# Finer start-up pipeline for the first weight units: smaller load chunks, a split load of the third weight tile, fewer warm-up matmuls and a reordered vector stream

A Trainium2 kernel in raw Bass, reviewed for correctness before it was run.

## The reference

~~~python
import jax, jax.numpy as jnp
from jax import lax
import numpy as np
D_MODEL = 2048
BATCH = 1
SEQ = 256
DEPTH = 1
DEC_BATCH = 8
DEC_SEQ = 8
PAST_LEN = 2048
PAGE_SIZE = 128
MIX_WIDTH = D_MODEL
POOL_WIDTH = MIX_WIDTH // 2
POOL_WINDOWS = (2, 4, 8, 16)
POOL_GROUPS = len(POOL_WINDOWS)
POOL_GROUP_DIM = POOL_WIDTH // POOL_GROUPS
POOL_CACHE = max(POOL_WINDOWS) - 1
HG_WIDTH = MIX_WIDTH - POOL_WIDTH
HG_HEAD_DIM = 128
HG_HEADS = HG_WIDTH // HG_HEAD_DIM
CHUNK = 16
D_FF = ((8 * D_MODEL // 3 + 255) // 256) * 256
IN_COLS = POOL_WIDTH + 4 * HG_WIDTH
EPS = 1e-6
kernel_name = "hybrid_pool_hgrn2_decode_step"
def rms_norm(x, g):
    x32 = x.astype(jnp.float32)
    y = x32 * lax.rsqrt(jnp.mean(x32 * x32, axis=-1, keepdims=True) + EPS)
    return (y * g.astype(jnp.float32)).astype(x.dtype)
def pool_mix(u, prev, pos0, w_pool, pool_scale):
    B, T, _ = u.shape
    full = jnp.concatenate([prev.astype(u.dtype), u], axis=1)
    cs = jnp.cumsum(full.astype(jnp.float32), axis=1)
    cs = jnp.concatenate([jnp.zeros((B, 1, POOL_WIDTH), jnp.float32), cs], axis=1)
    end = cs[:, POOL_CACHE + 1:]
    pos = pos0 + jnp.arange(T)
    means = []
    for gi, w in enumerate(POOL_WINDOWS):
        sl = slice(gi * POOL_GROUP_DIM, (gi + 1) * POOL_GROUP_DIM)
        start = cs[:, POOL_CACHE + 1 - w:POOL_CACHE + 1 - w + T, sl]
        cnt = jnp.minimum(pos + 1, w).astype(jnp.float32)[None, :, None]
        means.append((end[..., sl] - start) / cnt)
    pooled = jnp.concatenate(means, axis=-1) - u.astype(jnp.float32)
    pooled = pooled.reshape(B, T, POOL_GROUPS, POOL_GROUP_DIM)
    out = jnp.einsum('btgc,gcd->btgd', pooled, w_pool.astype(jnp.float32))
    out = out.reshape(B, T, POOL_WIDTH) * pool_scale.astype(jnp.float32)
    return out.astype(u.dtype), full[:, -POOL_CACHE:]
def hgrn2_recurrence(q, k, v, logf, S0):
    B, T, H, K = q.shape
    V = v.shape[-1]
    pad = (-T) % CHUNK
    n = (T + pad) // CHUNK
    def prep(a):
        a = jnp.pad(a.astype(jnp.float32), ((0, 0), (0, pad), (0, 0), (0, 0)))
        return a.reshape(B, n, CHUNK, H, a.shape[-1]).transpose(1, 0, 3, 2, 4)
    qs, ks, vs, gs = prep(q), prep(k), prep(v), prep(logf)
    causal = jnp.tril(jnp.ones((CHUNK, CHUNK), bool))[:, :, None]
    def step(S, inp):
        qc, kc, vc, gc = inp
        b = jnp.cumsum(gc, axis=2)
        diff = b[:, :, :, None, :] - b[:, :, None, :, :]
        decay = jnp.exp(jnp.where(causal, diff, -jnp.inf))
        scores = jnp.einsum('bhtk,bhsk,bhtsk->bhts', qc, kc, decay)
        o = (jnp.einsum('bhts,bhsv->bhtv', scores, vc)
             + jnp.einsum('bhtk,bhkv->bhtv', qc * jnp.exp(b), S))
        b_last = b[:, :, -1:, :]
        S = (jnp.exp(b_last[:, :, 0, :])[..., None] * S
             + jnp.einsum('bhsk,bhsv->bhkv', kc * jnp.exp(b_last - b), vc))
        return S, o
    S, o = lax.scan(step, S0.astype(jnp.float32), (qs, ks, vs, gs))
    o = o.transpose(1, 0, 3, 2, 4).reshape(B, n * CHUNK, H, V)[:, :T]
    return o, S
def run_group(x, pool_prev, S_prev, pos0, lbs, norm1, w_in, w_pool, pool_scale,
              hg_norm, w_o, norm2, w_gate, w_up, w_down, norm_f):
    B, T, _ = x.shape
    pools, states = [], []
    for l in range(DEPTH):
        h = rms_norm(x, norm1[l])
        z = h @ w_in[l]
        u, q, f, i, g = jnp.split(
            z, [POOL_WIDTH, POOL_WIDTH + HG_WIDTH, POOL_WIDTH + 2 * HG_WIDTH,
                POOL_WIDTH + 3 * HG_WIDTH], axis=-1)
        pool_out, pool_new = pool_mix(u, pool_prev[l], pos0, w_pool[l], pool_scale[l])
        lb = lbs[l]
        forget = lb + (1.0 - lb) * jax.nn.sigmoid(f.astype(jnp.float32))
        logf = jnp.log(forget)
        k_in = 1.0 - forget
        q_f = jax.nn.silu(q.astype(jnp.float32))
        heads = lambda a: a.reshape(B, T, HG_HEADS, HG_HEAD_DIM)
        o, S_new = hgrn2_recurrence(heads(q_f), heads(k_in), heads(i), heads(logf), S_prev[l])
        o = o * lax.rsqrt(jnp.mean(o * o, axis=-1, keepdims=True) + EPS)
        o = o * hg_norm[l].astype(jnp.float32).reshape(HG_HEADS, HG_HEAD_DIM)
        o = o.reshape(B, T, HG_WIDTH) * jax.nn.silu(g.astype(jnp.float32))
        mix = jnp.concatenate([pool_out, o.astype(x.dtype)], axis=-1) @ w_o[l]
        x = x + mix
        h2 = rms_norm(x, norm2[l])
        x = x + (jax.nn.silu(h2 @ w_gate[l]) * (h2 @ w_up[l])) @ w_down[l]
        pools.append(pool_new)
        states.append(S_new.astype(S_prev.dtype))
    return rms_norm(x, norm_f), jnp.stack(pools), jnp.stack(states)
def setup_inputs(seed: int = 0) -> dict:
    key = jax.random.key(seed)
    ks = jax.random.split(key, 20)
    nrm = lambda k, s, sc: jax.random.normal(k, s, jnp.float32) * sc
    return {
        "x_prompt": nrm(ks[0], (BATCH, SEQ, D_MODEL), 1.0),
        "x_sample": nrm(ks[1], (DEC_BATCH, DEC_SEQ, D_MODEL), 1.0),
        "cache_pool": nrm(ks[2], (DEPTH, DEC_BATCH, POOL_CACHE, POOL_WIDTH), 1.0),
        "state_hgrn": nrm(ks[3], (DEPTH, DEC_BATCH, HG_HEADS, HG_HEAD_DIM, HG_HEAD_DIM), 0.3),
        "lb_param": nrm(ks[4], (DEPTH + 1, HG_WIDTH), 0.1),
        "norm1": 1.0 + nrm(ks[5], (DEPTH, D_MODEL), 0.02),
        "w_in": nrm(ks[6], (DEPTH, D_MODEL, IN_COLS), D_MODEL ** -0.5),
        "w_pool": nrm(ks[7], (DEPTH, POOL_GROUPS, POOL_GROUP_DIM, POOL_GROUP_DIM), POOL_GROUP_DIM ** -0.5),
        "pool_scale": 1.0 + nrm(ks[8], (DEPTH, POOL_WIDTH), 0.02),
        "hg_norm": 1.0 + nrm(ks[9], (DEPTH, HG_WIDTH), 0.02),
        "w_o": nrm(ks[10], (DEPTH, MIX_WIDTH, D_MODEL), MIX_WIDTH ** -0.5),
        "norm2": 1.0 + nrm(ks[11], (DEPTH, D_MODEL), 0.02),
        "w_gate": nrm(ks[12], (DEPTH, D_MODEL, D_FF), D_MODEL ** -0.5),
        "w_up": nrm(ks[13], (DEPTH, D_MODEL, D_FF), D_MODEL ** -0.5),
        "w_down": nrm(ks[14], (DEPTH, D_FF, D_MODEL), D_FF ** -0.5),
        "norm_f": 1.0 + nrm(ks[15], (D_MODEL,), 0.02),
    }
def reference(x_prompt, x_sample, cache_pool, state_hgrn, lb_param, norm1, w_in, w_pool,
              pool_scale, hg_norm, w_o, norm2, w_gate, w_up, w_down, norm_f):
    lbs = jnp.cumsum(jax.nn.softmax(lb_param.astype(jnp.float32), axis=0), axis=0)
    weights = (norm1, w_in, w_pool, pool_scale, hg_norm, w_o, norm2, w_gate, w_up, w_down, norm_f)
    pool_zero = jnp.zeros((DEPTH, BATCH, POOL_CACHE, POOL_WIDTH), x_prompt.dtype)
    state_zero = jnp.zeros((DEPTH, BATCH, HG_HEADS, HG_HEAD_DIM, HG_HEAD_DIM), state_hgrn.dtype)
    y_prompt, pool_state_prompt, hgrn_state_prompt = run_group(
        x_prompt, pool_zero, state_zero, 0, lbs, *weights)
    y_sample, pool_state_sample, hgrn_state_sample = run_group(
        x_sample, cache_pool, state_hgrn, PAST_LEN, lbs, *weights)
    return (y_prompt, y_sample, pool_state_prompt, hgrn_state_prompt, pool_state_sample, hgrn_state_sample)
_drawn_inputs = setup_inputs
def setup_inputs(seed=0):
    import zlib
    import numpy as np
    out = dict(_drawn_inputs(seed))
    spreads = {}
    factors = {'pool_scale': 5.481, 'hg_norm': 7.692, 'norm2': 4.665, 'norm_f': 2.739}
    for name, (base, spread) in spreads.items():
        noise = np.random.default_rng([zlib.crc32(name.encode()), seed]).standard_normal(out[name].shape)
        drawn = base * np.exp(spread * noise) if base else spread * noise
        out[name] = __import__('jax').numpy.asarray(drawn.astype(out[name].dtype))
    for name, factor in factors.items():
        out[name] = (out[name] * factor).astype(out[name].dtype)
    return out
~~~

## The kernel before

This version passed the check below.

Parts that the change does not touch are left out, as marked.

~~~python
from contextlib import ExitStack
import concourse.bass as bass
from concourse import mybir
F32 = mybir.dt.float32
F32R = mybir.dt.float32r
BF16 = mybir.dt.bfloat16
U32 = mybir.dt.uint32
ALU = mybir.AluOpType
ACT = mybir.ActivationFunctionType
MUL, ADD, SUB = ALU.mult, ALU.add, ALU.subtract
P = 128
D = 2048
KD = D // P
HD = D // 2
TP, NB, TS = 256, 8, 8
NS = NB * TS
HB, HS = NB // 2, NS // 2
N = TP + NS
CH = 128
NC = TP // CH
PW = 1024
WINDOWS = (2, 4, 8, 16)
NG = len(WINDOWS)
GC = PW // NG
CACHE = max(WINDOWS) - 1
HEADS = 8
FF = 5632
KF = FF // P
BLOCKS = 4
KB = KF // BLOCKS
EPS = 1e-6
LP, LS = 7, 3
PARAMS = (("norm1", KD), ("norm2", KD), ("norm_f", KD), ("lb_param", 2 * HEADS),
          ("pool_scale", PW // P), ("hg_norm", HEADS))
C_ID = 0
C_AI = C_ID + P
C_MP = C_AI + P
C_MS = C_MP + LP * P
C_BM = C_MS + LS * (NS // 2)
C_IC = C_BM + NB // 2
C_END = C_IC + NG * 16
U0 = 0
H0 = PW // P
O0 = H0 + 4 * HEADS
QSTEP = 32
F0 = O0 + KD
PER_BLOCK = 2 * KB + KD
PUTS = LP + LS + 2
# ... lines 49 to 67 left out
def hybrid_kernel(nc, cache_pool, state_hgrn, w_in, w_pool, w_o, w_gate, w_up, w_down,
                  consts, x_turned, w_first_two, w_first_pool, params,
                  y_turned, pool_prompt, hgrn_prompt, pool_sample, hgrn_sample):
    def by_rows(w):
# ... lines 72 to 75 left out
    with ctx:
        def keep(name, shape, dt=F32):
            return ctx.enter_context(nc.sbuf_tensor(name, shape, dt))
        def region(stack, tensors):
            return [stack.enter_context(nc.sbuf_tensor(n, s, d)) for n, s, d in tensors]
# ... lines 81 to 83 left out
        def sem(name):
            return ctx.enter_context(nc.semaphore(name))
        x1 = keep("x_res", [P, KD, N])
        a_hi = keep("a_hi", [P, KD, N], F32R)
        a_lo = keep("a_lo", [P, KD, N], F32R)
        raw = keep("w_raw", [P, 2, KD * P])
        whi = keep("w_hi", [P, 2, KD * P], F32R)
        wlo = keep("w_lo", [P, 2, KD * P], F32R)
# ... lines 92 to 114 left out
            yg, = region(st, [("yg", [P, KD, N], F32)])
        early = ExitStack()
        zf, = region(early, [("zf", [P, N], F32)])
        zq, ga = region(early, [(n, [P, N], F32) for n in ("zq", "ga")])
        tl = region(early, [(f"t{l}", [P, (N if l <= LS else TP) // 2 ** (l + 1), 4], F32) for l in range(LP + 1)])
        qr = region(early, [(f"qr{l}", [P, N if l <= LS else TP], F32) for l in range(LP + 1)])
        kx0, kp = region(early, [("kx0", [P, N], F32), ("kp", [P, TP], F32)])
        km = region(early, [(f"km{l}", [P, CH], F32) for l in range(LP)])
        ks = [kx0[:, TP:N]] + [t[:, :] for t in region(early, [(f"ks{l}", [P, NS], F32) for l in range(1, LS + 1)])]
        UW = CACHE + TP + NB * (CACHE + TS)
        uu, wa, wb, pooled, tails = passing([
            ("uu", [P, 2, 2, UW], F32), ("wa", [P, 2, UW], F32), ("wb", [P, 2, UW], F32), ("pooled", [P, 2, N], F32),
            ("tails", [P, 2, NS + CACHE], F32)])
        late = ExitStack()
        vv, = region(late, [("vv", [P, N], F32)])
        tm, qm = region(late, [("tm", [P, 3, P], F32), ("qm", [P, NB * QSTEP], F32)])
        vt, kt = region(late, [("vt", [P, 3, P], F32), ("kt", [P, 2, P], F32)])
        sc, scs = region(late, [("sc", [P, NC, CH], F32), ("scs", [P, P], F32)])
        s0, sn = region(late, [("s0", [P, NB, P], F32), ("sn", [P, NB, P], F32)])
        k3, v3 = region(late, [("k3", [P, 2, P], F32R), ("v3", [3 * HS, 2, P], F32R)])
        vm, = region(late, [("vm", [P, 2, HB, P], F32R)])
        s1, s2, dg = region(late, [("s1", [P, P], F32), ("s2", [P, P], F32), ("dg", [P, N], F32)])
        late.close()
        early.close()
        bank = [ctx.enter_context(nc.psum_tensor(f"bank{i}", [P, 512], F32)) for i in range(8)]
        zb, (SA, SB, SC, TV, TK, OT) = bank[:2], bank[2:]
        ident = cst[:, C_ID:C_ID + P]
        def pcol(name, i):
            at = 0
            for n, r in PARAMS:
                if n == name:
                    return par[:, bass.ds(i + at, 1)]
                at += r
        raw_loaded = [sem("raw_loaded0"), sem("raw_loaded1")]
        hi_ready, lo_ready, piece_used, unit_read = (sem(n) for n in ("hi_ready", "lo_ready", "piece_used", "unit_read"))
        ident_loaded, masks_loaded, par_loaded, wp_loaded, cache_loaded, s0_loaded = (
            sem(n) for n in ("ident_loaded", "masks_loaded", "par_loaded", "wp_loaded",
                             "cache_loaded", "s0_loaded"))
        x_loaded = [sem(f"x_loaded{chunk}") for chunk in range(6)]
        w_first = [sem(f"w_first{chunk}") for chunk in range(6)]
        first_hi, first_lo, w2_loaded, w3_loaded = (
            sem(n) for n in ("first_hi", "first_lo", "w2_loaded", "w3_loaded"))
        fill_done, lb_max, lb_exp, lb_ready = (
            sem(n) for n in ("fill_done", "lb_max", "lb_exp", "lb_ready"))
        dve_link, newton_step = sem("dve_link"), sem("newton_step")
        xsq_act, xsq_dve, first_kept, rms_sum, rms_mean, rms_std, stat_mm = (
            sem(n) for n in ("xsq_act", "xsq_dve", "first_kept", "rms_sum", "rms_mean", "rms_std", "stat_mm"))
        ahi_ready, alo_ready = (sem(n) for n in ("ahi_ready", "alo_ready"))
        t_ones, tails_ready, sc_zero, acc_zero, pad_zero, cache_tr, cache_in, win_step, win_ready, fix_ready, pooled_ready = (
            sem(n) for n in ("t_ones", "tails_ready", "sc_zero", "acc_zero", "pad_zero", "cache_tr", "cache_in", "win_step", "win_ready", "fix_ready",
                             "pooled_ready"))
        pool_mm, mp_hi_s, mp_lo_s, st_tr, st_copied, out_done = (
            sem(n) for n in ("pool_mm", "mp_hi_s", "mp_lo_s", "st_tr", "st_copied", "out_done"))
        zf_tanh, f_ready, prod_ready, q_ready, qr_ready, qm_ready, kx_ready, km_ready = (
            sem(n) for n in ("zf_tanh", "f_ready", "prod_ready", "q_ready", "qr_ready", "qm_ready", "kx_ready",
                             "km_ready"))
        v_tr, k_tr, vt_ready, kt_ready, vm_ready, sc_mm, sc_put, put_go = (
            sem(n) for n in ("v_tr", "k_tr", "vt_ready", "kt_ready", "vm_ready", "sc_mm", "sc_put", "put_go"))
        v3_hi, v3_lo, k3_lo = (sem(n) for n in ("v3_hi", "v3_lo", "k3_lo"))
        st_mm, s1_ready, s2_ready, s2_stored, sdec_ready, sn_mm, sn_ready, sn_stored = (
            sem(n) for n in ("st_mm", "s1_ready", "s2_ready", "s2_stored", "sdec_ready", "sn_mm", "sn_ready", "sn_stored"))
        o_mm, o_squared, o_std, o_rec, o_scaled, o_back = (
            sem(n) for n in ("o_mm", "o_squared", "o_std", "o_rec", "o_scaled", "o_back"))
        g_act, gated, gm_hi, gm_lo, oss_fill, qm_zero = (
            sem(n) for n in ("g_act", "gated", "gm_hi", "gm_lo", "oss_fill", "qm_zero"))
        x1_sq, x1_acc, h2_hi, h2_lo = (sem(n) for n in ("x1_sq", "x1_acc", "h2_hi", "h2_lo"))
        ffn_mean, gate_act, hid_ready, hid_hi, hid_lo = (
            sem(n) for n in ("ffn_mean", "gate_act", "hid_ready", "hid_hi", "hid_lo"))
        yg_ready, x2_sq, x2_acc, last_sq, y_mean, y_scaled, y_diag, y_spread = (
            sem(n) for n in ("yg_ready", "x2_sq", "x2_acc", "last_sq", "y_mean", "y_scaled", "y_diag", "y_spread"))
        block = ctx.enter_context(nc.Block())
        def after(eng, semaphore, value):
            if not isinstance(value, int) or value > 0:
                eng.wait_ge(semaphore, value)
        HALF = ((0, 8), (8, 16))
        def first_raw(chunk):
            both = raw[:, :, :].rearrange("p s x -> p (s x)")[:, 2 * CHUNKS[chunk][0] * P:2 * CHUNKS[chunk][1] * P]
            return both.rearrange("p (k u c) -> p k u c", u=2, c=P)
        def side_by_side(w, chunk):
            return w[:, :, CHUNKS[chunk][0] * P:CHUNKS[chunk][1] * P].rearrange("p u (k c) -> p k u c", c=P)
        CHUNKS = ((0, 2), (2, 4), (4, 6), (6, 8), (8, 12), (12, 16))
        BEHIND = (1, 3, 5, 7, 11)
        HALF_D = ((0, 8), (8, KB))
        Y_TOKENS = (0, P, N - P)
        Y_PIECES = ((0, 2), (2, 4), (4, 7), (7, 10), (10, 13), (13, 16))
        def blocks_of(ap, level, n):
            return ap[:, 0:n].rearrange("p (m a j) -> p m a j", a=2, j=2 ** level)
        def times(level, n, lo, t0=0):
            m, m0 = n // 2 ** (level + 1), t0 // 2 ** (level + 1)
            return tl[level][:, m0:m0 + m, lo:lo + 2].unsqueeze(3).to_broadcast([P, m, 2, 2 ** level])
        def prod_in(level, which):
            m = (N if level < LS else TP) // 2 ** (level + 1)
            return tl[level][:, 0:m, which:which + 1].rearrange("p (m a) q -> p m (a q)", a=2)
        def second_turned(ap):
            return ap[:, CH:TP][:, ::-1]
        def half_of(ap, level, a):
            return ap.rearrange("p (m a j) -> p m a j", a=2, j=2 ** level)[:, :, a, :]
        def spaced(ap):
            return ap.rearrange("p (g t) -> p g t", t=HS)[:, :, 0:2 * TS]
        def spaced_half(ap, level):
            return spaced(ap).rearrange("p g (m a j) -> p g m a j", a=2, j=2 ** level)[:, :, :, 1, :]
        def grouped(ap, level):
            return ap.rearrange("p (g m j) -> p g m j", g=NB // 2, j=2 ** level)
        def left_halves(ap, level):
            step = 2 ** (level + 1)
            return bass.AP(ap.tensor, ap.offset, [ap.ap[0], [CH + 2 ** level, NC], [step, CH // step], [1, 2 ** level]])
        def facing(ap, level, j):
            size = 2 ** (level + 1)
            return bass.AP(ap.tensor, ap.offset + HS * j + 2 ** level,
                           [ap.ap[0], [CH + HS * (CH // HS - 1 - 2 * j), NC], [size, HS // size], [1, 2 ** level]])
        def facing_out(ap, level, j):
            return bass.AP(ap.tensor, ap.offset + HS // 2 * j,
                           [ap.ap[0], [(CH + HS * (CH // HS - 1 - 2 * j)) // 2, NC], [2 ** level, HS // 2 ** (level + 1)],
                            [1, 2 ** level]])
        def right_half(ap, level):
            return ap.rearrange("p (m a j) -> p m a j", a=2, j=2 ** level)[:, :, 1, :]
        def kept(u):
            return xsq[:, 12 + u, :]
        def load_x(eng, chunk):
            k0, k1 = CHUNKS[chunk]
            eng.dma_start(x1[:, k0:k1, :], x_turned[:, k0:k1, :]).then_inc(x_loaded[chunk], 16)
        def store_turned(eng, first):
            for i in range(first, len(Y_PIECES), 2):
                a, b = Y_PIECES[i]
                eng.wait_ge(y_scaled, i + 1)
                eng.dma_start(y_turned[:, a:b, :], yg[:, a:b, :]).then_inc(out_done, 16)
        def first_weights(eng, chunk):
            k0, k1 = CHUNKS[chunk]
            eng.dma_start(raw[:, :, :].rearrange("p s x -> p (s x)").rearrange("p (k c) -> p k c", c=2 * P)[:, k0:k1, :],
                          w_first_two[:, k0:k1, :]).then_inc(w_first[chunk], 16)
        @block.sync
        def _(sp):
            def load(n, par_, view, tiles, col):
                after(sp, lo_ready, 2 * n - 6)
                k0, nk = tiles
                sp.dma_start(raw[:, par_, 0:nk * P].rearrange("p (k c) -> p k c", c=P),
                             view[:, bass.ds(k0, nk), bass.ds(col, P)]).then_inc(raw_loaded[par_], 16)
            for chunk in range(6):
                first_weights(sp, chunk)
                load_x(sp, chunk)
            def pool_tile(n, par_):
                return sp.dma_start(raw[:, par_, :].rearrange("p (k c) -> p k c", c=P), w_first_pool[n - 2])
            sp.dma_start(cst[:, C_ID:C_ID + P], consts[:, C_ID:C_ID + P]).then_inc(ident_loaded, 16)
            sp.wait_ge(first_lo, 4)
            pool_tile(2, 0).then_inc(w2_loaded, 16)
            sp.wait_ge(first_lo, 6)
            pool_tile(3, 1).then_inc(w3_loaded, 16)
            sp.dma_start(cache_t[:, :], cache_pool[0].rearrange("b t c -> (b t) c")).then_inc(cache_loaded, 16)
            sp.dma_start(cst[:, C_AI:C_END], consts[:, C_AI:C_END]).then_inc(masks_loaded, 16)
            for n in range(U0 + 4, H0):
                sp.wait_ge(lo_ready, 2 * n - 6)
                pool_tile(n, n % 2).then_inc(raw_loaded[n % 2], 16)
                if n == U0 + 4:
                    sp.dma_start(wp[:, :, :, :], w_pool[0].rearrange("g (k p) d -> p g k d", p=P)).then_inc(wp_loaded, 16)
            sp.dma_start(pool_sample[0, :, 0:CACHE - TS, :], cache_pool[0, :, TS:CACHE, :]).then_inc(out_done, 16)
            with sp.Fori(0, HEADS) as h:
                for j, part in enumerate((2, 1, 3, 4)):
                    load(H0 + 4 * h + j, j % 2, win_v, (0, KD), part * PW + h * P)
            with sp.Fori(0, KD // 2) as i:
                for k in range(2):
                    load(O0 + 2 * i + k, k, wo_v, (0, KD), (2 * i + k) * P)
            with sp.Fori(0, BLOCKS) as b:
                with sp.Fori(0, KB) as j:
                    for k, view in enumerate((wg_v, wu_v)):
                        load(F0 + PER_BLOCK * b + 2 * j + k, k, view, (0, KD), (b * KB + j) * P)
                with sp.Fori(0, KD // 2) as j:
                    for k in range(2):
                        load(F0 + 2 * KB + PER_BLOCK * b + 2 * j + k, k, wd_v, (b * KB, KB), (2 * j + k) * P)
            store_turned(sp, 0)
            sp.wait_ge(s2_stored, 16 * HEADS)
            sp.wait_ge(sn_stored, 16 * HEADS)
            sp.wait_ge(out_done, 16 * (3 + len(Y_PIECES)))
        @block.tensor
        def _(pe):
            def unit(n, par_, rhs, halves=HALF, between=(None, None), tile_wait=None,
                     after_tile=None, own_bank=None, read=None):
                after(pe, unit_read, n - 1 if read is None else read)
                last_k = halves[1][1] - 1
                for p, (k0, k1) in enumerate(halves):
                    pe.wait_ge(hi_ready, 2 * n + p - 3)
                    pe.wait_ge(lo_ready, 2 * n + p - 3)
                    for k in range(k0, k1):
                        if tile_wait is not None:
                            tile_wait(k)
                        r_hi, r_lo = rhs(k)
                        cols = slice(k * P, (k + 1) * P)
                        out = (zb[par_] if own_bank is None else own_bank)[:, 0:N]
                        pe.matmul(out, whi[:, par_, cols], r_hi, start=(k == 0), stop=False)
                        pe.matmul(out, whi[:, par_, cols], r_lo, start=False, stop=False)
                        last = pe.matmul(out, wlo[:, par_, cols], r_hi, start=False, stop=(k == last_k))
                        if k == k1 - 1:
                            last.then_inc(piece_used, 1)
                        if after_tile is not None:
                            after_tile(k)
                    if between[p] is not None:
                        between[p]()
            def a_rhs(k):
                return a_hi[:, k, :], a_lo[:, k, :]
            def m_rhs(k):
                if k < HEADS:
                    return bp_hi[:, k, :], bp_lo[:, k, :]
                return bh_hi[:, k - HEADS, :], bh_lo[:, k - HEADS, :]
            def h_rhs(k):
                return h_hi[:, k, :], h_lo[:, k, :]
            def keep_busy(count):
                for _ in range(count):
                    pe.matmul(OT[:, :].rearrange("p (a b) -> p a b", b=P), ones[:, :],
                              ones[:, :].unsqueeze(1).to_broadcast([P, 4, P]), start=True, stop=True)
            pe.wait_ge(fill_done, 1)
            keep_busy(5)
            for k in range(KD):
                pe.wait_ge(ahi_ready, k + 1)
                pe.wait_ge(alo_ready, k + 1)
                cols = slice(k * P, (k + 1) * P)
                for chunk in range(6):
                    if k == CHUNKS[chunk][0]:
                        pe.wait_ge(first_hi, chunk + 1)
                        pe.wait_ge(first_lo, chunk + 1)
                for u in range(2):
                    out = zb[u][:, 0:N]
                    pe.matmul(out, whi[:, u, cols], a_hi[:, k, :], start=(k == 0), stop=False)
                    pe.matmul(out, whi[:, u, cols], a_lo[:, k, :], start=False, stop=False)
                    last = pe.matmul(out, wlo[:, u, cols], a_hi[:, k, :], start=False, stop=(k == KD - 1))
                    if u == 0 and k == HALF[0][1] - 1:
                        last.then_inc(piece_used, 1)
                    if k == KD - 1:
                        last.then_inc(piece_used, 1 + u)
            def rms_first():
                pe.wait_ge(fill_done, 3)
                pe.wait_ge(xsq_dve, 5)
                pe.matmul(TK[:, 0:N], ones[:, :], xsq[:, 0, :], start=True, stop=True).then_inc(rms_sum, 1)
            def cache_tiles(g):
                pe.wait_ge(ident_loaded, 16)
                pe.wait_ge(cache_loaded, 16)
                after(pe, cache_in, g)
                for c in range(2):
                    cols = slice((2 * g + c) * P, (2 * g + c + 1) * P)
                    last = pe.transpose(OT[:, c * P:c * P + NB * CACHE], cache_t[:, cols],
                                        ident[0:NB * CACHE, 0:NB * CACHE])
                last.then_inc(cache_tr, 1)
            def pool_states(g):
                pe.wait_ge(tails_ready, g + 1)
                after(pe, st_copied, g)
                for c in range(2):
                    last = pe.transpose(TK[0:NS + CACHE, c * P:(c + 1) * P], tails[:, c, :], ident)
                last.then_inc(st_tr, 1)
            def pool_product(g):
                pe.wait_ge(wp_loaded, 16)
# ... lines 363 to 384 left out
            pe.wait_ge(fill_done, 3)
            unit(U0 + 2, 0, a_rhs, between=(lambda: cache_tiles(0), None), own_bank=SC, read=0)
            unit(U0 + 3, 1, a_rhs, between=(None, lambda: cache_tiles(1)), after_tile=spread_rms, own_bank=TV, read=0)
            pe.wait_ge(first_kept, 1)
            unit(U0 + 4, 0, a_rhs, between=(None, fourth_end), read=0)
            pe.wait_ge(first_kept, 2)
            unit(U0 + 5, 1, a_rhs, between=(None, fifth_end), read=0)
            unit(U0 + 6, 0, a_rhs, between=(sixth_mid, sixth_end))
            unit(U0 + 7, 1, a_rhs, between=(None, lambda: pool_product(2)))
            def rec_scores(r, n):
                pe.wait_ge(kx_ready, (LP + 1) * (r + 1))
# ... lines 396 to 493 left out
            with pe.Fori(0, HEADS - 1) as i:
# ... lines 495 to 497 left out
                scored_late(H0 + 4 * i + 7, 1, i + 1)
            def part_of(j, k0, k1, used=0):
                for k in range(k0, k1):
                    if k % 8 == 0:
                        pe.wait_ge(hi_ready, 2 * (O0 + j) + k // 8 - 3)
# ... lines 503 to 571 left out
                ffn(b, False, False)
            ffn(BLOCKS - 1, False, True)
        @block.scalar
        def _(act):
            def split_hi(n, par_, halves=HALF):
                act.wait_ge(raw_loaded[par_], 8 * (n - par_) - 16)
                for p, tiles in enumerate(halves):
                    hi_piece(n, par_, p, tiles)
            def hi_piece(n, par_, p, tiles):
                k0, k1 = tiles
                after(act, piece_used, 2 * n + p - 3)
                act.activation(whi[:, par_, k0 * P:k1 * P], raw[:, par_, k0 * P:k1 * P], ACT.Copy)\
                   .then_inc(hi_ready, 1)
            act.dma_start(par[:, :], params[:, :]).then_inc(par_loaded, 16)
            act.wait_ge(fill_done, 3)
            act.activation(warm[:, 0:1], epst[:, 0:1], ACT.Sqrt)
            def square(k0):
                act.activation(xsq[:, k0:k0 + 4, :], x1[:, k0:k0 + 4, :], ACT.Square).then_inc(xsq_act, 1)
            def first_piece(chunk):
                act.wait_ge(w_first[chunk], 16)
                act.activation(side_by_side(whi, chunk), first_raw(chunk), ACT.Copy).then_inc(first_hi, 1)
            def cache_copy(g):
                act.wait_ge(cache_tr, g + 1)
                after(act, pooled_ready, g - 1)
                act.wait_ge(pad_zero, 1)
                for c in range(2):
                    seqs = uu[:, g % 2, c, CACHE + TP:UW].rearrange("p (b t) -> p b t", b=NB)[:, :, 0:CACHE]
                    last = act.activation(seqs, OT[:, c * P:c * P + NB * CACHE].rearrange("p (b t) -> p b t", b=NB),
                                          ACT.Copy)
                last.then_inc(cache_in, 1)
            first_piece(0)
            act.wait_ge(par_loaded, 16)
            for k in range(KD):
                for chunk in range(6):
                    if k == CHUNKS[chunk][0]:
                        act.wait_ge(x_loaded[chunk], 16)
                act.activation(a_hi[:, k, :], x1[:, k, :], ACT.Copy, scale=pcol("norm1", k)).then_inc(ahi_ready, 1)
                if k in BEHIND:
                    first_piece(BEHIND.index(k) + 1)
            act.wait_ge(w2_loaded, 16)
            hi_piece(2, 0, 0, HALF[0])
            square(0)
            square(4)
            hi_piece(2, 0, 1, HALF[1])
            square(8)
            square(12)
            act.wait_ge(w3_loaded, 16)
            hi_piece(3, 1, 0, HALF[0])
            hi_piece(3, 1, 1, HALF[1])
            act.wait_ge(xsq_dve, 2)
            for u in range(2):
                act.wait_ge(piece_used, 2 * u + 2)
                act.activation(kept(u), zb[u][:, 0:N], ACT.Copy).then_inc(first_kept, 1)
            cache_copy(0)
            split_hi(U0 + 4, 0)
            act.wait_ge(rms_sum, 1)
            act.activation(xsq[:, 1, :], TK[:, 0:N], ACT.Sqrt, bias=epst[:, 0:1], scale=1.0 / D).then_inc(rms_std, 1)
            act.activation(xsq[:, 2, :], TK[:, 0:N], ACT.Identity, bias=epst[:, 0:1], scale=1.0 / D).then_inc(rms_mean, 1)
            def tail_copy(g):
                act.wait_ge(unit_read, U0 + 2 * g + 2)
                act.wait_ge(cache_in, g + 1)
                after(act, st_tr, g)
                for c in range(2):
                    row = uu[:, g % 2, c, :]
                    act.activation(tails[:, c, 0:NS].rearrange("p (b t) -> p b t", b=NB),
                                   row[:, CACHE + TP:UW].rearrange("p (b t) -> p b t", b=NB)[:, :, CACHE:CACHE + TS],
                                   ACT.Copy)
                    last = act.activation(tails[:, c, NS:], row[:, TP:TP + CACHE], ACT.Copy)
                last.then_inc(tails_ready, 1)
            def state_copy(g):
                act.wait_ge(st_tr, g + 1)
                act.activation(st_new[:, g * TP:(g + 1) * TP], TK[0:NS + CACHE, 0:TP], ACT.Copy).then_inc(st_copied, 1)
            def pool_hi(g):
                for ct, bk in enumerate((SA, SB)):
                    j = 2 * g + ct
                    act.wait_ge(pool_mm, j + 1)
                    act.activation(bp_hi[:, j, :], bk[:, 0:N], ACT.Copy, scale=pcol("pool_scale", j)).then_inc(mp_hi_s, 1)
            cache_copy(1)
            split_hi(U0 + 5, 1)
            tail_copy(0)
            act.wait_ge(lb_max, 1)
# ... lines 653 to 655 left out
            state_copy(0)
            split_hi(U0 + 6, 0)
            state_copy(1)
            pool_hi(0)
            split_hi(U0 + 7, 1)
            pool_hi(1)
            tail_copy(2)
            cache_copy(3)
            state_copy(2)
            split_hi(U0 + 8, 0)
            pool_hi(2)
            def forget(h, n):
# ... lines 668 to 776 left out
            act.wait_ge(raw_loaded[0], 8 * (O0 + 2) - 16)
            hi_piece(O0 + 2, 0, 0, HALF[0])
            rec_scale(HEADS - 1)
            rec_stores(HEADS - 1)
            gate_split(HEADS - 1)
            hi_piece(O0 + 2, 0, 1, HALF[1])
            def h2_part(j):
                act.wait_ge(unit_read, O0 + j + 1)
# ... lines 785 to 797 left out
            def ffn(b, first, final):
# ... lines 799 to 813 left out
                with act.Fori(1 if first else 0, KB - 1) as j:
                    pair(j, HALF)
                pair(KB - 1, HALF_D)
                nd = n0 + 2 * KB
# ... lines 818 to 851 left out
        def _(dve):
            links = [0]
            def link(ins):
                links[0] += 1
                ins.then_inc(dve_link, 1)
                dve.wait_ge(dve_link, links[0])
            def split_lo(n, par_, halves=HALF):
                for p, tiles in enumerate(halves):
                    lo_piece(n, par_, p, tiles)
            def lo_piece(n, par_, p, tiles):
                dve.wait_ge(hi_ready, 2 * n + p - 3)
                cols = slice(tiles[0] * P, tiles[1] * P)
                dve.tensor_tensor(wlo[:, par_, cols], raw[:, par_, cols], whi[:, par_, cols].bitcast(F32), SUB)\
                   .then_inc(lo_ready, 1)
            def done(n):
# ... lines 867 to 894 left out
            def lower_bound():
# ... lines 896 to 900 left out
                dve.tensor_scalar(lbt[:, 3, :], lbt[:, 4, :], 0.5, 0.5, MUL, ADD).then_inc(lb_ready, 1)
            def first_piece(chunk):
                dve.wait_ge(first_hi, chunk + 1)
                dve.tensor_tensor(side_by_side(wlo, chunk), first_raw(chunk),
                                  side_by_side(whi, chunk).bitcast(F32), SUB).then_inc(first_lo, 1)
            first_piece(0)
            for k in range(KD):
                dve.wait_ge(ahi_ready, k + 1)
                dve.scalar_tensor_tensor(out=a_lo[:, k, :], in0=x1[:, k, :], scalar=pcol("norm1", k),
                                         in1=a_hi[:, k, :].bitcast(F32), op0=MUL, op1=SUB).then_inc(alo_ready, 1)
                if k in BEHIND:
                    first_piece(BEHIND.index(k) + 1)
            lo_piece(2, 0, 0, HALF[0])
            lower_bound_max()
            def fold(out, a, b, count):
# ... lines 916 to 918 left out
            fold(xsq[:, 0:4, :], xsq[:, 0:4, :], xsq[:, 4:8, :], 1)
            lo_piece(2, 0, 1, HALF[1])
            dve.wait_ge(xsq_act, 4)
            fold(xsq[:, 8:12, :], xsq[:, 8:12, :], xsq[:, 12:16, :], 2)
            lo_piece(3, 1, 0, HALF[0])
            fold(xsq[:, 0:4, :], xsq[:, 0:4, :], xsq[:, 8:12, :], 3)
            lo_piece(3, 1, 1, HALF[1])
            fold(xsq[:, 0:2, :], xsq[:, 0:2, :], xsq[:, 2:4, :], 4)
            fold(xsq[:, 0, :], xsq[:, 0, :], xsq[:, 1, :], 5)
            lo_piece(U0 + 4, 0, 0, HALF[0])
            def newton(y, mean, tmp):
                def step(ins):
# ... lines 931 to 942 left out
            def u_part(ft):
                g, c = ft // 2, ft % 2
                if g:
                    done(U0 + ft)
                else:
                    dve.wait_ge(first_kept, ft + 1)
                after(dve, pooled_ready, g - 1)
                after(dve, tails_ready, g - 1)
                row = uu[:, g % 2, c, :]
                z = kept(c) if g == 0 else (SC, TV)[c] if g == 1 else zb[c]
                dve.tensor_tensor(row[:, CACHE:CACHE + TP], z[:, 0:TP], rbc[:, 0:TP], MUL)
                dve.tensor_tensor(row[:, CACHE + TP:UW].rearrange("p (b t) -> p b t", b=NB)[:, :, CACHE:CACHE + TS],
                                  z[:, TP:N].rearrange("p (b t) -> p b t", b=NB),
                                  rbc[:, TP:N].rearrange("p (b t) -> p b t", b=NB), MUL).then_inc(unit_read, 1)
            def pool_means(g):
                win = (wa, wb, wa, wb)[g]
                inv = 1.0 / WINDOWS[g]
                dve.wait_ge(win_ready, g + 1)
                after(dve, pool_mm, 2 * g)
                dve.tensor_tensor(pooled[:, :, 0:16], win[:, :, CACHE:CACHE + 16],
                                  cst[:, C_IC + 16 * g:C_IC + 16 * g + 16].unsqueeze(1).to_broadcast([P, 2, 16]),
                                  MUL).then_inc(fix_ready, 1)
                for c in range(2):
                    def seqs(ap):
                        return ap[:, c, CACHE + TP:UW].rearrange("p (b t) -> p b t", b=NB)[:, :, CACHE:CACHE + TS]
                    dve.scalar_tensor_tensor(out=pooled[:, c, TP:N].rearrange("p (b t) -> p b t", b=NB),
                                             in0=seqs(win), scalar=inv, in1=seqs(uu[:, g % 2]), op0=MUL, op1=SUB)
                dve.scalar_tensor_tensor(out=pooled[:, :, 16:TP], in0=win[:, :, CACHE + 16:CACHE + TP], scalar=inv,
                                         in1=uu[:, g % 2, :, CACHE + 16:CACHE + TP], op0=MUL, op1=SUB)
                dve.wait_ge(fix_ready, g + 1)
                dve.tensor_tensor(pooled[:, :, 0:16], pooled[:, :, 0:16], uu[:, g % 2, :, CACHE:CACHE + 16], SUB)\
                   .then_inc(pooled_ready, 1)
            def pool_lo(g):
                for ct, bk in enumerate((SA, SB)):
                    j = 2 * g + ct
                    dve.wait_ge(mp_hi_s, j + 1)
                    dve.scalar_tensor_tensor(out=bp_lo[:, j, :], in0=bk[:, 0:N], scalar=pcol("pool_scale", j),
                                             in1=bp_hi[:, j, :].bitcast(F32), op0=MUL, op1=SUB).then_inc(mp_lo_s, 1)
            lo_piece(U0 + 4, 0, 1, HALF[1])
            u_part(0)
            u_part(1)
            u_part(2)
            u_part(3)
            lo_piece(U0 + 5, 1, 0, HALF[0])
            dve.wait_ge(masks_loaded, 16)
            lo_piece(U0 + 5, 1, 1, HALF[1])
            pool_means(0)
            pool_means(1)
            u_part(4)
            split_lo(U0 + 6, 0)
            pool_lo(0)
            lower_bound()
            u_part(5)
            split_lo(U0 + 7, 1)
            pool_lo(1)
            pool_means(2)
            u_part(6)
            split_lo(U0 + 8, 0)
            pool_lo(2)
            u_part(7)
            def products(h):
                dve.wait_ge(f_ready, h + 1)
                after(dve, sdec_ready, h)
                after(dve, kx_ready, (LP + 1) * h)
                for l in range(LP):
                    if l:
                        dve.wait_ge(prod_ready, LP * h + l)
                    m = (N if l < LS else TP) // 2 ** (l + 1)
                    dve.tensor_tensor(tl[l + 1][:, 0:m // 2, 1:3], prod_in(l, 1), prod_in(l, 2), MUL)\
                       .then_inc(prod_ready, 1)
            def queries(h):
                dve.wait_ge(q_ready, h + 1)
                after(dve, o_mm, h)
                dve.tensor_tensor(qr[0][:, :].rearrange("p (m a) -> p m a", a=2),
                                  zq[:, :].rearrange("p (m a) -> p m a", a=2), tl[0][:, :, 1:3], MUL)\
                   .then_inc(qr_ready, 1)
                for l in range(LP):
# ... lines 1020 to 1149 left out
            rec_sample_state(HEADS - 1)
            lo_piece(O0 + 2, 0, 0, HALF[0])
            dve.wait_ge(o_back, HEADS)
            rec_gate(HEADS - 1, turned_bank())
# ... lines 1154 to 1161 left out
            mixed_sum(0, 0)
            lo_piece(O0 + 2, 0, 1, HALF[1])
            mixed_sum(1, 1)
            mixed_lo(0)
# ... lines 1166 to 1171 left out
            def ffn(b, first, final):
# ... lines 1173 to 1197 left out
                with dve.Fori(1 if first else 0, KB - 1) as j:
                    pair(j, HALF)
                pair(KB - 1, HALF_D)
                nd = n0 + 2 * KB
# ... lines 1202 to 1238 left out
        def _(pool):
# ... lines 1240 to 1247 left out
            for g, w in enumerate(WINDOWS):
                pool.wait_ge(unit_read, U0 + 2 * g + 2)
                pool.wait_ge(cache_in, g + 1)
                after(pool, pooled_ready, g)
# ... lines 1252 to 1333 left out
INS = ["cache_pool", "state_hgrn", "w_in", "w_pool", "w_o", "w_gate", "w_up", "w_down"]
OUTS = [(P, KD, N), (1, 1, CACHE, PW), (1, 1, HEADS, P, P), (1, NB, CACHE, PW), (1, NB, HEADS, P, P)]
def kernel(**inputs):
# ... lines 1337 to 1350 left out
    args = [nc.dram_tensor(n, a.shape, mybir.dt.from_np(a.dtype), kind="ExternalInput").ap() for n, a in arrays.items()]
    args += [nc.dram_tensor(f"out_{i}", s, F32, kind="ExternalOutput").ap() for i, s in enumerate(OUTS)]
    hybrid_kernel(nc, *args)
    r = run(nc, [arrays], core_ids=[0])
    y = r.results[0]["out_0"].transpose(2, 1, 0).reshape(N, D)
    states = tuple(r.results[0][f"out_{i}"] for i in range(1, len(OUTS)))
    return (y[0:TP].reshape(1, TP, D), y[TP:N].reshape(NB, TS, D)) + states
~~~

## The change

The change shortens the start of the kernel, where the tensor engine waits for the first weights and activations. The first two weight units and x arrive in nine chunks instead of six, so splitting and multiplying can start after one K-tile, and fewer warm-up matmuls are issued. The third weight tile is loaded in two halves, so that its first half can be split while the second half is still arriving. One square moves ahead of that load's wait, and one low-part split for unit 5 moves ahead of two pooling reads, so that the next matmuls are fed sooner.

~~~diff
--- before.py
+++ after.py
@@ -144,15 +144,17 @@
             for n, r in PARAMS:
                 if n == name:
                     return par[:, bass.ds(i + at, 1)]
                 at += r
+        CHUNKS = ((0, 1), (1, 2), (2, 4), (4, 6), (6, 8), (8, 10), (10, 12), (12, 14), (14, 16))
+        BEHIND = (0, 1, 3, 5, 7, 9, 11, 13)
         raw_loaded = [sem("raw_loaded0"), sem("raw_loaded1")]
         hi_ready, lo_ready, piece_used, unit_read = (sem(n) for n in ("hi_ready", "lo_ready", "piece_used", "unit_read"))
         ident_loaded, masks_loaded, par_loaded, wp_loaded, cache_loaded, s0_loaded = (
             sem(n) for n in ("ident_loaded", "masks_loaded", "par_loaded", "wp_loaded",
                              "cache_loaded", "s0_loaded"))
-        x_loaded = [sem(f"x_loaded{chunk}") for chunk in range(6)]
-        w_first = [sem(f"w_first{chunk}") for chunk in range(6)]
+        x_loaded = [sem(f"x_loaded{chunk}") for chunk in range(len(CHUNKS))]
+        w_first = [sem(f"w_first{chunk}") for chunk in range(len(CHUNKS))]
         first_hi, first_lo, w2_loaded, w3_loaded = (
             sem(n) for n in ("first_hi", "first_lo", "w2_loaded", "w3_loaded"))
         fill_done, lb_max, lb_exp, lb_ready = (
             sem(n) for n in ("fill_done", "lb_max", "lb_exp", "lb_ready"))
@@ -191,10 +193,8 @@
             both = raw[:, :, :].rearrange("p s x -> p (s x)")[:, 2 * CHUNKS[chunk][0] * P:2 * CHUNKS[chunk][1] * P]
             return both.rearrange("p (k u c) -> p k u c", u=2, c=P)
         def side_by_side(w, chunk):
             return w[:, :, CHUNKS[chunk][0] * P:CHUNKS[chunk][1] * P].rearrange("p u (k c) -> p k u c", c=P)
-        CHUNKS = ((0, 2), (2, 4), (4, 6), (6, 8), (8, 12), (12, 16))
-        BEHIND = (1, 3, 5, 7, 11)
         HALF_D = ((0, 8), (8, KB))
         Y_TOKENS = (0, P, N - P)
         Y_PIECES = ((0, 2), (2, 4), (4, 7), (7, 10), (10, 13), (13, 16))
         def blocks_of(ap, level, n):
@@ -248,17 +248,20 @@
                 after(sp, lo_ready, 2 * n - 6)
                 k0, nk = tiles
                 sp.dma_start(raw[:, par_, 0:nk * P].rearrange("p (k c) -> p k c", c=P),
                              view[:, bass.ds(k0, nk), bass.ds(col, P)]).then_inc(raw_loaded[par_], 16)
-            for chunk in range(6):
+            for chunk in range(len(CHUNKS)):
                 first_weights(sp, chunk)
                 load_x(sp, chunk)
-            def pool_tile(n, par_):
-                return sp.dma_start(raw[:, par_, :].rearrange("p (k c) -> p k c", c=P), w_first_pool[n - 2])
+            def pool_tile(n, par_, tiles=(0, KD)):
+                k0, k1 = tiles
+                return sp.dma_start(raw[:, par_, k0 * P:k1 * P].rearrange("p (k c) -> p k c", c=P),
+                                    w_first_pool[n - 2][:, k0:k1, :])
             sp.dma_start(cst[:, C_ID:C_ID + P], consts[:, C_ID:C_ID + P]).then_inc(ident_loaded, 16)
-            sp.wait_ge(first_lo, 4)
-            pool_tile(2, 0).then_inc(w2_loaded, 16)
-            sp.wait_ge(first_lo, 6)
+            sp.wait_ge(first_lo, 5)
+            for tiles in HALF:
+                pool_tile(2, 0, tiles).then_inc(w2_loaded, 16)
+            sp.wait_ge(first_lo, len(CHUNKS))
             pool_tile(3, 1).then_inc(w3_loaded, 16)
             sp.dma_start(cache_t[:, :], cache_pool[0].rearrange("b t c -> (b t) c")).then_inc(cache_loaded, 16)
             sp.dma_start(cst[:, C_AI:C_END], consts[:, C_AI:C_END]).then_inc(masks_loaded, 16)
             for n in range(U0 + 4, H0):
@@ -320,14 +323,14 @@
                 for _ in range(count):
                     pe.matmul(OT[:, :].rearrange("p (a b) -> p a b", b=P), ones[:, :],
                               ones[:, :].unsqueeze(1).to_broadcast([P, 4, P]), start=True, stop=True)
             pe.wait_ge(fill_done, 1)
-            keep_busy(5)
+            keep_busy(3)
             for k in range(KD):
                 pe.wait_ge(ahi_ready, k + 1)
                 pe.wait_ge(alo_ready, k + 1)
                 cols = slice(k * P, (k + 1) * P)
-                for chunk in range(6):
+                for chunk in range(len(CHUNKS)):
                     if k == CHUNKS[chunk][0]:
                         pe.wait_ge(first_hi, chunk + 1)
                         pe.wait_ge(first_lo, chunk + 1)
                 for u in range(2):
@@ -601,18 +604,19 @@
                 last.then_inc(cache_in, 1)
             first_piece(0)
             act.wait_ge(par_loaded, 16)
             for k in range(KD):
-                for chunk in range(6):
+                for chunk in range(len(CHUNKS)):
                     if k == CHUNKS[chunk][0]:
                         act.wait_ge(x_loaded[chunk], 16)
                 act.activation(a_hi[:, k, :], x1[:, k, :], ACT.Copy, scale=pcol("norm1", k)).then_inc(ahi_ready, 1)
                 if k in BEHIND:
                     first_piece(BEHIND.index(k) + 1)
+            square(0)
             act.wait_ge(w2_loaded, 16)
             hi_piece(2, 0, 0, HALF[0])
-            square(0)
             square(4)
+            act.wait_ge(w2_loaded, 32)
             hi_piece(2, 0, 1, HALF[1])
             square(8)
             square(12)
             act.wait_ge(w3_loaded, 16)
@@ -980,11 +984,11 @@
                                              in1=bp_hi[:, j, :].bitcast(F32), op0=MUL, op1=SUB).then_inc(mp_lo_s, 1)
             lo_piece(U0 + 4, 0, 1, HALF[1])
             u_part(0)
             u_part(1)
+            lo_piece(U0 + 5, 1, 0, HALF[0])
             u_part(2)
             u_part(3)
-            lo_piece(U0 + 5, 1, 0, HALF[0])
             dve.wait_ge(masks_loaded, 16)
             lo_piece(U0 + 5, 1, 1, HALF[1])
             pool_means(0)
             pool_means(1)
~~~

## The check

The check is the build for the chip, then a run in the instruction-level simulator with its race detector on. The run must end, and the outputs must be finite and agree with the reference within bounds. The ways it can end:

A. it passes
B. a data race: two accesses to the same memory (SBUF, PSUM or DRAM) that nothing orders, a PSUM bank conflict among them
C. a semaphore race: a wait that different increments can meet, or an increment or clear that is not ordered with a wait and can change what the wait sees
D. deadlock or hang: instructions wait on each other for ever, whether the build finds the cycle, the simulator stops, or the run times out
E. NaN or inf turns up in an output or on the way
F. wrong values: finite, but they differ from the reference by more than the check allows
G. a read of memory that was never written or still holds another tile's data, or an access out of bounds
H. the build refuses the kernel: no space, an operand or instruction that the hardware rules do not allow, or a check of the builder such as low-precision accumulation
I. the chip stops the program with an error

## The review, before the run

**Chunk tables.** `CHUNKS` has nine entries covering 0..16 without gap. `BEHIND` has eight, so `first_piece(BEHIND.index(k) + 1)` issues chunks 1..8 after `first_piece(0)`. ACT and DVE run the same sequence, and each chunk is split before the K-tile where PE waits for `first_hi`/`first_lo` at `chunk + 1`. `x_loaded` and `w_first` keep one semaphore per chunk. The visible declarations grow from 116 to 122 semaphores, below the 256 on the core, of which some are reserved. One-tile chunks give matching shapes `[P, 1, 2, P]`. Safe.

**Reuse of `raw`.** The flat layout places K-tiles 0..7 of both first units in slot 0, which is chunks 0..4. `sp.wait_ge(first_lo, 5)` therefore covers slot 0, and DVE's low split follows ACT's high split of the same chunk. `len(CHUNKS)` covers slot 1. Safe.

**Unit 2 counts.** `hi_piece(2, 0, 0)` needs `piece_used` 1 and the second half needs 2. Both come from the first product loop, as before. `hi_ready` and `lo_ready` keep their order.

**`square(0)` moved up.** All x chunks have been waited for by then, and `xsq_act` still counts 1..4. Safe.

**`keep_busy(3)`.** It only writes OT, which the same engine overwrites later. Safe.

**DVE reorder.** `lo_piece(U0 + 5, 1, 0)` needs `hi_ready` 7. ACT reaches that after `cache_copy(1)`, `raw_loaded[1]` 16 and `piece_used` 7, which come from unit 3 and `lo_ready` 4. In the visible code none of these needs `u_part(2)` or `u_part(3)`, so no cycle appears.

PE may now start the first half of unit 5 before those reads of SC and TV. That half writes only `zb[1]`, whose earlier reader is covered by `pe.wait_ge(first_kept, 2)`. The second half needs `lo_ready` 8, which still follows `u_part(3)`, so `fifth_end` is ordered as before.

**Least trusted: `w2_loaded`.** SP now issues two DMAs back to back on one semaphore:

`for tiles in HALF: pool_tile(2, 0, tiles).then_inc(w2_loaded, 16)`

No wait separates them. ACT uses the intermediate count: `act.wait_ge(w2_loaded, 16)`, then `hi_piece(2, 0, 0, HALF[0])` reads `raw[:, 0, 0:1024]`, and only later `act.wait_ge(w2_loaded, 32)`.

The Trainium skill's "DMA: Bandwidth & Descriptors" says that the engines of one transfer finish independently, that transfers from one issuing engine do not complete in FIFO order, and that two DMAs in flight need separate semaphores. With 128 partitions each half spreads over 16 engines, each posting +1. Ten increments from the first half and six from the second already make 16 while part of the first half is still missing. Sixteen increments from the second half would also do it.

So the wait for 16 does not identify the first transfer, and the ACT read of the first half is not ordered after its load. The wait for 32 is sound, because it needs both.

The surrounding code avoids this pattern. `x_loaded` and `w_first` are per chunk, `w3_loaded` is separate, and the two `raw_loaded` semaphores are protected by the `lo_ready` wait before each reload. `out_done` has several transfers in flight, but the visible code waits only for its final total. The old `w2_loaded` had a single DMA.

The simulator may happen to deliver the halves in order with right values, but its race detector should object to a wait that different increments can meet. A semaphore per half would close it.

**Numerics and layout.** `w_first_pool[n - 2][:, k0:k1, :]` matches the destination columns, and no arithmetic changes.

Chances: A 15%, B 8%, C 70%, D 2%, E 1%, F 1%, G 1%, H 2%, I 0%.

Forecast: C

## The result

The version failed with a semaphore race.

~~~text
SemaphoreRace: Activation (I-3050) waits for semaphore $132 w2_loaded >= 16, which can be met by SP (I-72) (incremented it to 16) and also by SP (I-73) (incremented it to 32): on hardware the wait may pass after either.
~~~

## The repair

A later version passed the same check. Against the failing version:

~~~diff
--- before.py
+++ after.py
@@ -148,20 +148,20 @@
         CHUNKS = ((0, 1), (1, 2), (2, 4), (4, 6), (6, 8), (8, 10), (10, 12), (12, 14), (14, 16))
         BEHIND = (0, 1, 3, 5, 7, 9, 11, 13)
         raw_loaded = [sem("raw_loaded0"), sem("raw_loaded1")]
         hi_ready, lo_ready, piece_used, unit_read = (sem(n) for n in ("hi_ready", "lo_ready", "piece_used", "unit_read"))
         ident_loaded, masks_loaded, par_loaded, wp_loaded, cache_loaded, s0_loaded = (
             sem(n) for n in ("ident_loaded", "masks_loaded", "par_loaded", "wp_loaded",
                              "cache_loaded", "s0_loaded"))
         x_loaded = [sem(f"x_loaded{chunk}") for chunk in range(len(CHUNKS))]
         w_first = [sem(f"w_first{chunk}") for chunk in range(len(CHUNKS))]
-        first_hi, first_lo, w2_loaded, w3_loaded = (
-            sem(n) for n in ("first_hi", "first_lo", "w2_loaded", "w3_loaded"))
+        w2_loaded = [sem("w2_loaded0"), sem("w2_loaded1")]
+        first_hi, first_lo, w3_loaded = (sem(n) for n in ("first_hi", "first_lo", "w3_loaded"))
         fill_done, lb_max, lb_exp, lb_ready = (
             sem(n) for n in ("fill_done", "lb_max", "lb_exp", "lb_ready"))
         dve_link, newton_step = sem("dve_link"), sem("newton_step")
         xsq_act, xsq_dve, first_kept, rms_sum, rms_mean, rms_std, stat_mm = (
             sem(n) for n in ("xsq_act", "xsq_dve", "first_kept", "rms_sum", "rms_mean", "rms_std", "stat_mm"))
         ahi_ready, alo_ready = (sem(n) for n in ("ahi_ready", "alo_ready"))
         t_ones, tails_ready, sc_zero, acc_zero, pad_zero, cache_tr, cache_in, win_step, win_ready, fix_ready, pooled_ready = (
             sem(n) for n in ("t_ones", "tails_ready", "sc_zero", "acc_zero", "pad_zero", "cache_tr", "cache_in", "win_step", "win_ready", "fix_ready",
                              "pooled_ready"))
@@ -252,20 +252,20 @@
             for chunk in range(len(CHUNKS)):
                 first_weights(sp, chunk)
                 load_x(sp, chunk)
             def pool_tile(n, par_, tiles=(0, KD)):
                 k0, k1 = tiles
                 return sp.dma_start(raw[:, par_, k0 * P:k1 * P].rearrange("p (k c) -> p k c", c=P),
                                     w_first_pool[n - 2][:, k0:k1, :])
             sp.dma_start(cst[:, C_ID:C_ID + P], consts[:, C_ID:C_ID + P]).then_inc(ident_loaded, 16)
             sp.wait_ge(first_lo, 5)
-            for tiles in HALF:
-                pool_tile(2, 0, tiles).then_inc(w2_loaded, 16)
+            for p, tiles in enumerate(HALF):
+                pool_tile(2, 0, tiles).then_inc(w2_loaded[p], 16)
             sp.wait_ge(first_lo, len(CHUNKS))
             pool_tile(3, 1).then_inc(w3_loaded, 16)
             sp.dma_start(cache_t[:, :], cache_pool[0].rearrange("b t c -> (b t) c")).then_inc(cache_loaded, 16)
             sp.dma_start(cst[:, C_AI:C_END], consts[:, C_AI:C_END]).then_inc(masks_loaded, 16)
             for n in range(U0 + 4, H0):
                 sp.wait_ge(lo_ready, 2 * n - 6)
                 pool_tile(n, n % 2).then_inc(raw_loaded[n % 2], 16)
                 if n == U0 + 4:
                     sp.dma_start(wp[:, :, :, :], w_pool[0].rearrange("g (k p) d -> p g k d", p=P)).then_inc(wp_loaded, 16)
@@ -606,22 +606,22 @@
             act.wait_ge(par_loaded, 16)
             for k in range(KD):
                 for chunk in range(len(CHUNKS)):
                     if k == CHUNKS[chunk][0]:
                         act.wait_ge(x_loaded[chunk], 16)
                 act.activation(a_hi[:, k, :], x1[:, k, :], ACT.Copy, scale=pcol("norm1", k)).then_inc(ahi_ready, 1)
                 if k in BEHIND:
                     first_piece(BEHIND.index(k) + 1)
             square(0)
-            act.wait_ge(w2_loaded, 16)
+            act.wait_ge(w2_loaded[0], 16)
             hi_piece(2, 0, 0, HALF[0])
             square(4)
-            act.wait_ge(w2_loaded, 32)
+            act.wait_ge(w2_loaded[1], 16)
             hi_piece(2, 0, 1, HALF[1])
             square(8)
             square(12)
             act.wait_ge(w3_loaded, 16)
             hi_piece(3, 1, 0, HALF[0])
             hi_piece(3, 1, 1, HALF[1])
             act.wait_ge(xsq_dve, 2)
             for u in range(2):
                 act.wait_ge(piece_used, 2 * u + 2)
~~~

## Why

The fault is the pair of half loads of unit 2 that share one semaphore, together with a wait on its half-way value. SP issues

`for tiles in HALF:`
`    pool_tile(2, 0, tiles).then_inc(w2_loaded, 16)`

with nothing between the two transfers. The total on `w2_loaded` is 32. ACT takes the value 16 to mean that the first half has landed:

`act.wait_ge(w2_loaded, 16)`
`hi_piece(2, 0, 0, HALF[0])`

`hi_piece` then reads `raw[:, 0, 0:1024]`, the destination of the first transfer only.

A count of 16 does not say whose increments it holds. The Trainium skill's "DMA: Bandwidth & Descriptors" states that each transfer's increment comes as separate steps from engines that finish independently, and that completion is not FIFO per issuing engine. Sixteen from the first half satisfy the wait, and so do ten from the first and six from the second. Only the first case makes the read safe.

This is the tool's message. In the simulated run SP's I-72 raised the semaphore to 16 and I-73 raised it to 32, so the transfers completed in that order. The checker objects because the ACT wait for 16 could equally be met by I-73. The wait `act.wait_ge(w2_loaded, 32)` does not appear in the message. It needs both full increments and is sound.

Before the change, `w2_loaded` had one transfer and one wait for 16, so the count had one meaning. Splitting the load kept the semaphore and gave 16 a second meaning.

The repair makes `w2_loaded = [sem("w2_loaded0"), sem("w2_loaded1")]`. SP posts half `p` on `w2_loaded[p]`, and ACT waits for 16 on `w2_loaded[0]` before the first piece and for 16 on `w2_loaded[1]` before the second. Each wait can now be met only by the full increment of the transfer whose bytes are read next. That is a cure, not a way of silencing the check: the missing order between load and read now exists. Both loads stay in flight together, so the overlap that the split was meant to give is kept.

Every changed line of the repair belongs to this cure. Taking `w2_loaded` out of the tuple with `first_hi`, `first_lo` and `w3_loaded` is the declaration side of it.

The nine chunks, the earlier `square(0)`, `keep_busy(3)` and the moved `lo_piece(U0 + 5, 1, 0, HALF[0])` are untouched by the repair. The repaired version passed with them in place, so they are not the cause and the check finds no second fault in them.

A different repair would have ACT wait for 32 before both pieces. It is sound by the same counting but gives up the early start on the first half (not run).

The evidence does not settle whether the failing version's output values were right in the simulator, since the run is reported only as a semaphore race. It also does not show how often a chip would complete the halves in a harmful order.

## On a chip

Yes, it can do harm: the Trainium skill's "DMA: Bandwidth & Descriptors" reports stale partitions measured on trn2 when two transfers in flight shared a semaphore, and asks for one semaphore per in-flight slot. By the code, ACT could then split old bytes of `raw[:, 0, 0:1024]`, left from the first two units, into `whi`. How large the output error would be depends on whether the new bytes arrive before DVE subtracts `whi` from `raw`, and nothing shown measures it.

## The review in hindsight

The review was right, in both cause and letter. The deciding step was to look past the total on `w2_loaded` and ask which increments could make up the intermediate 16 that ACT waits for. The example of ten increments from one half and six from the other answered it. The other example, all sixteen from the second half while the first is missing, does not hold by the page the review cites: an engine's increment lands only after that engine's earlier writes, and by the review's own count both halves spread over the same sixteen engines.

It separated the sound wait for 32 from the unsound wait for 16, which agrees with the message naming only the latter. It also saw that the simulator could complete the halves in order and still object. The I-72 and I-73 values in the message show exactly that order.

The comparison with `x_loaded`, `w_first`, `w3_loaded` and `raw_loaded` made the new pattern stand out, and the proposed cure of a semaphore per half is the one the repair uses. The places it called safe, such as the `raw` reuse waits and the DVE reorder, are unchanged in the version that passed. No other flaw shows.

## What to carry to other kernels

When one load is split into several transfers, look again at its semaphore: a wait below the total of all the increments that may be in flight does not identify any one transfer. Give each in-flight piece its own semaphore, or wait for the full total before reading any piece. Issue order on one queue is no substitute, and a simulated run in which the pieces finish in order does not make such a wait safe.
